# A change to a kernel

A Trainium2 kernel in Tile. Each change is traced through the code before it is run; then its result is given, and at the end why.

## The inputs

From the reference program:

~~~python
D_MODEL = 1024
BATCH = 1
SEQ = 512
DEPTH = 2
N_MIXERS = 2
CHUNK = 64
A_HEADS = 8
A_DK = 128
A_DV = 128
A_CONV = 5
A_W = A_HEADS * A_DK
A_VW = A_HEADS * A_DV
A_CONV_CH = 2 * A_W + A_VW
A_IN = 2 * A_W + 2 * A_VW + 4 * A_HEADS
B_HEADS = 4
B_DK = 128
B_DV = 256
B_RANK = 16
B_TAU = 16.0
B_KW = B_HEADS * B_DK
B_VW = B_HEADS * B_DV
B_IN = 2 * B_KW + 2 * B_VW + 2 * B_RANK
D_FF = 4 * D_MODEL
DEEPNORM_ALPHA = (2 * DEPTH) ** 0.25
DEEPNORM_BETA = (8 * DEPTH) ** -0.25
LN_EPS = 1e-5
RMS_EPS = 1e-6
N_A_LAYERS = (DEPTH + 1) // 2
N_B_LAYERS = DEPTH // 2
kernel_name = "hybrid_gdn_gla_deepnorm_encoder"
F32 = jnp.float32
_drawn_inputs = setup_inputs
def setup_inputs(seed: int = 0) -> dict:
    key = jax.random.key(seed)
    ks = jax.random.split(key, 20)
    nrm = jax.random.normal
    x = nrm(ks[0], (BATCH, SEQ, D_MODEL), F32)
    a_w_in = nrm(ks[1], (N_A_LAYERS, D_MODEL, A_IN), F32) * D_MODEL ** -0.5
    a_conv = nrm(ks[2], (N_A_LAYERS, A_CONV, A_CONV_CH), F32) * A_CONV ** -0.5
    a_alog = jnp.log(jax.random.uniform(ks[3], (N_A_LAYERS, 2, A_HEADS), F32, 1.0, 16.0))
    dt = jnp.exp(jax.random.uniform(ks[4], (N_A_LAYERS, 2, A_HEADS), F32, math.log(1e-3), math.log(1e-1)))
    a_dt_bias = dt + jnp.log(-jnp.expm1(-dt))
    a_norm_g = 1.0 + 0.02 * nrm(ks[5], (N_A_LAYERS, A_DV), F32)
    a_w_out = nrm(ks[6], (N_A_LAYERS, A_VW, D_MODEL), F32) * (A_VW ** -0.5 * DEEPNORM_BETA)
    b_w_in = nrm(ks[7], (N_B_LAYERS, D_MODEL, B_IN), F32) * D_MODEL ** -0.5
    b_gate_w2 = nrm(ks[8], (N_B_LAYERS, 2, B_RANK, B_KW), F32) * B_RANK ** -0.5
    b_gate_b = 0.1 * nrm(ks[9], (N_B_LAYERS, 2, B_KW), F32)
    b_norm_g = 1.0 + 0.02 * nrm(ks[10], (N_B_LAYERS, B_DV), F32)
    b_w_out = nrm(ks[11], (N_B_LAYERS, B_VW, D_MODEL), F32) * (B_VW ** -0.5 * DEEPNORM_BETA)
    ln1_g = 1.0 + 0.02 * nrm(ks[12], (DEPTH, D_MODEL), F32)
    ln1_b = 0.02 * nrm(ks[13], (DEPTH, D_MODEL), F32)
    mlp_w1 = nrm(ks[14], (DEPTH, D_MODEL, D_FF), F32) * D_MODEL ** -0.5
    mlp_w2 = nrm(ks[15], (DEPTH, D_FF, D_MODEL), F32) * (D_FF ** -0.5 * DEEPNORM_BETA)
    ln2_g = 1.0 + 0.02 * nrm(ks[16], (DEPTH, D_MODEL), F32)
    ln2_b = 0.02 * nrm(ks[17], (DEPTH, D_MODEL), F32)
    return {"x": x, "a_w_in": a_w_in, "a_conv": a_conv, "a_alog": a_alog, "a_dt_bias": a_dt_bias,
            "a_norm_g": a_norm_g, "a_w_out": a_w_out, "b_w_in": b_w_in, "b_gate_w2": b_gate_w2,
            "b_gate_b": b_gate_b, "b_norm_g": b_norm_g, "b_w_out": b_w_out, "ln1_g": ln1_g,
            "ln1_b": ln1_b, "mlp_w1": mlp_w1, "mlp_w2": mlp_w2, "ln2_g": ln2_g, "ln2_b": ln2_b}
def setup_inputs(seed=0):
    import zlib
    import numpy as np
    out = dict(_drawn_inputs(seed))
    spreads = {}
    factors = {'a_norm_g': 8.0, 'b_gate_b': 6.308, 'b_norm_g': 8.0}
    for name, (base, spread) in spreads.items():
        noise = np.random.default_rng([zlib.crc32(name.encode()), seed]).standard_normal(out[name].shape)
        drawn = base * np.exp(spread * noise) if base else spread * noise
        out[name] = __import__('jax').numpy.asarray(drawn.astype(out[name].dtype))
    for name, factor in factors.items():
        out[name] = (out[name] * factor).astype(out[name].dtype)
    return out
~~~

## The kernel

This version passes the check below. Parts that the changes do not touch are left out, as marked.

~~~python
import contextlib
import math
import numpy as np
import concourse.bass as bass
from concourse import mybir
from concourse.masks import make_identity
F32 = mybir.dt.float32
F32R = mybir.dt.float32r
BF16 = mybir.dt.bfloat16
F16 = mybir.dt.float16
AF = mybir.ActivationFunctionType
ALU = mybir.AluOpType
AX = mybir.AxisListType
PSUM = bass.MemoryType.PSUM
P = 128
S = 512
D = 1024
KT = D // P
NT = S // P
FF = 4096
ALPHA = 4.0 ** 0.25
LN_EPS = 1e-5
RMS_EPS = 1e-6
class Ctx:
    def __init__(self, tc, nc, pools):
        self.tc, self.nc = tc, nc
        self.const, self.big, self.wst, self.whl, self.small = pools
        nc_ = nc
        self.ident = self.const.tile([P, P], F32, name="ident")
        make_identity(nc_, self.ident[:, :])
        self.xth = self.xtl = self.xt = None
        self.dma_i = 0
        nc.scalar.preload_act_table_set("natural_log_exp_and_others")
    def dma(self, out, in_):
        self.dma_i += 1
        eng = self.nc.sync
        eng.dma_start(out, in_)
    def exp_ln_after(self, ins):
        with self.tc.issue_after(ins.ins):
            self.nc.scalar.preload_act_table_set("natural_log_exp_and_others")
    @contextlib.contextmanager
    def banks(self, **bufs):
        with contextlib.ExitStack() as es:
            self.psum = {tag: es.enter_context(self.tc.tile_pool(name="ps" + tag, bufs=n, space=PSUM))
                         for tag, n in bufs.items()}
            yield
    def bank(self, shape, dt, name, tag):
        return self.psum[tag].tile(list(shape), dt, name=name, tag=tag)
    def split(self, src, shape, pool=None):
        nc = self.nc
        if pool is None:
            hi = self.whl.tile(shape, F32R, name="wh", tag="wh")
            lo = self.whl.tile(shape, F32R, name="wl", tag="wl")
        else:
            hi = pool[0].tile(shape, F32R, name="wxh", tag="wxh", bufs=pool[1])
            lo = pool[0].tile(shape, F32R, name="wxl", tag="wxl", bufs=pool[1])
        nc.scalar.copy(hi, src)
        nc.vector.tensor_tensor(lo, src, hi.bitcast(F32), ALU.subtract)
        return hi, lo
    def wcols(self, w, c0, n=P, pool=None):
        st = self.wst.tile([P, KT, n], F32, name="wst", tag="wst")
        self.dma(st, w[:, c0:c0 + n].rearrange("(k p) n -> p k n", p=P))
        return self.split(st, [P, KT, n], pool)
    def wrows(self, w, r0, c0, pool=None):
        st = self.wst.tile([P, 2, 512], F32, name="wst", tag="wst")
        self.dma(st, w[r0:r0 + 2 * P, c0:c0 + 512].rearrange("(k p) n -> p k n", p=P))
        return self.split(st, [P, 2, 512], pool)
    def mm3(self, ps, ah, al, bh, bl, start, stop):
        mm = self.nc.tensor.matmul
        mm(ps, ah, bh, start=start, stop=False)
        mm(ps, ah, bl, start=False, stop=False)
        mm(ps, al, bh, start=False, stop=stop)
    def proj_cm(self, w, c0, tag, n=P, name="pj"):
        wh, wl = self.wcols(w, c0, n)
        ps = self.bank([P, S], F32, name=name, tag=tag)
        for k in range(KT):
            self.mm3(ps[:n, :], wh[:, k, :], wl[:, k, :], self.xth[:, k, :], self.xtl[:, k, :],
                     k == 0, k == KT - 1)
        return ps
    def proj_halves(self, specs):
        out = [self.bank([P, S], F32, name=name, tag=tag) for _, name, tag in specs]
        for hf in range(2):
            sl = slice(hf * 256, hf * 256 + 256)
            for ps, ((wh, wl), _, _) in zip(out, specs):
                n = wh.shape[-1]
                for k in range(KT):
                    self.mm3(ps[:n, sl], wh[:, k, :], wl[:, k, :], self.xth[:, k, sl], self.xtl[:, k, sl],
                             k == 0, k == KT - 1)
        return out
    def new_x(self):
        self.xth = self.big.tile([P, KT, S], F32R, name="xth", tag="xth")
        self.xtl = self.big.tile([P, KT, S], F32R, name="xtl", tag="xtl")
    def xpose(self, t, src, tags=("tp",)):
        nc = self.nc
        for q in range(2):
            ps = self.bank([P, 4, P], F32, name="tp", tag=tags[(2 * t + q) % len(tags)])
            for i in range(4):
                k = 4 * q + i
                nc.tensor.transpose(ps[:, i, :], src[:, k * P:(k + 1) * P], self.ident)
            hi = self.xth[:, 4 * q:4 * q + 4, t * P:(t + 1) * P]
            lo = self.xtl[:, 4 * q:4 * q + 4, t * P:(t + 1) * P]
            nc.scalar.copy(hi, ps)
            nc.vector.tensor_tensor(lo, ps, hi.bitcast(F32), ALU.subtract)
    def rsqrt(self, out, x, n, scale, eps):
        nc = self.nc
        v = self.small.tile([P, n], F32, name="rsv", tag="rsv")
        y = self.small.tile([P, n], F32, name="rsy", tag="rsy")
        t = self.small.tile([P, n], F32, name="rst", tag="rst")
        nc.vector.tensor_scalar(v, x, scale, eps, ALU.mult, ALU.add)
        nc.scalar.activation(y, v, AF.Ln)
        nc.scalar.activation(y, y, AF.Exp, scale=-0.5)
        nc.vector.tensor_tensor(t, y, y, ALU.mult)
        nc.vector.tensor_tensor(t, t, v, ALU.mult)
        nc.vector.tensor_scalar(t, t, -0.5, 1.5, ALU.mult, ALU.add)
        nc.vector.tensor_tensor(out, y, t, ALU.mult)
    def load_ln(self, g, b, tile):
        out = []
        for i in range(4):
            t = tile(i)
            src = (g, b)[i // 2]
            self.nc.gpsimd.dma_start(t, src[512 * (i % 2):512 * (i % 2) + 512].partition_broadcast(P))
            out.append(t)
        return out
    def layernorm(self, z, out, par, last=False):
        nc = self.nc
        st = self.small.tile([P, 2, 6], F32, name="bst", tag="bst")
        mv = self.small.tile([P, 2], F32, name="bmv", tag="bmv")
        rstd = self.small.tile([P, 1], F32, name="rstd", tag="rstd")
# ... lines 129 to 140 left out
    def new_xt(self):
        self.xt = [self.big.tile([P, D], F32, name=f"xt{t}", tag=f"xt{t}") for t in range(NT)]
    def xh(self, t):
        return [self.xt[t][:, 0:512], self.xt[t][:, 512:1024]]
    def out_part(self, w, ks, lhs, z, tag, hf):
        nc = self.nc
        ws = [self.wrows(w, k * P, hf * 512) for k in ks[::2]]
        for t in range(NT):
            ps = self.bank([P, 512], F32, name="oa", tag=tag)
            sl = slice(t * P, (t + 1) * P)
            for i, k in enumerate(ks):
                ah, al = lhs(k, sl)
                wh, wl = ws[i // 2]
                self.mm3(ps, ah, al, wh[:, i % 2, :], wl[:, i % 2, :], i == 0, i == len(ks) - 1)
            nc.vector.scalar_tensor_tensor(z[t][hf], z[t][hf], ALPHA, ps, ALU.mult, ALU.add)
# ... lines 156 to 171 left out
def mlp(c, w1, w2, g, b, out=None, extra=None):
    tc, nc = c.tc, c.nc
    G = 4
    GF = FF // G // P
    with c.banks(pj=2, ac=4, tp=2), tc.tile_pool(name="mlp", bufs=2) as pool:
        wx = (pool, 5)
        par = c.load_ln(g, b, lambda i: pool.tile([P, 512], F32, name=f"ln{i}", bufs=1))
        def act(ps, ah, al):
            r = pool.tile([P, S], F32, name="r", tag="r")
            nc.scalar.activation(r, ps, AF.Relu)
            nc.vector.tensor_tensor(r, r, r, ALU.mult)
            nc.scalar.copy(ah, r)
            nc.vector.tensor_tensor(al, r, ah.bitcast(F32), ALU.subtract)
        def first(gi):
            ah = pool.tile([P, GF, S], F32R, name="ah", tag="ah")
            al = pool.tile([P, GF, S], F32R, name="al", tag="al")
            f0 = 0
            if gi == 0:
                f0 = 4
                specs = [(c.wcols(w1, f * P, pool=wx if f == 3 else None), "pj", ("pj", "pj", "ac", "ac")[f]) for f in range(f0)]
                for f, ps in enumerate(c.proj_halves(specs)):
                    act(ps, ah[:, f, :], al[:, f, :])
            for f in range(f0, GF):
                act(c.proj_cm(w1, (gi * GF + f) * P, "pj"), ah[:, f, :], al[:, f, :])
            return ah, al
        def evac(gi, t, hf, ps):
            xs = c.xh(t)[hf]
            if gi == 0:
                nc.vector.scalar_tensor_tensor(xs, xs, ALPHA, ps, ALU.mult, ALU.add)
            else:
                nc.vector.tensor_tensor(xs, xs, ps, ALU.add)
        def second(gi, ah, al):
            for hf in range(2):
# ... lines 205 to 215 left out
        def last(gi, ah, al):
            ws = [c.wrows(w2, (gi * GF + 2 * (i % 4)) * P, i // 4 * 512, pool=wx if i >= 3 else None) for i in range(8)]
            if out is None:
                c.new_x()
            for t in range(NT):
# ... lines 221 to 228 left out
                if out is None:
                    c.xpose(t, c.xt[t])
                else:
                    nc.sync.dma_start(out[t * P:(t + 1) * P, :], c.xt[t])
        prev = first(0)
        if extra:
            extra(lambda: pool.tile([P, P], F32, name="tmp", tag="tmp", bufs=2))
# ... lines 236 to 240 left out
def load_x(c, x, tags):
    c.new_xt()
    c.new_x()
    for t in range(NT):
        c.dma(c.xt[t], x[t * P:(t + 1) * P, :])
    for t in range(NT):
        c.xpose(t, c.xt[t], tags)
def sel_masks(c, pool, tmp):
# ... lines 249 to 251 left out
    for w in (1, 2, 4, 8, 16, 32, 64, 128):
        f = tmp().rearrange("p (a b) -> p a b", b=w)
        nc.gpsimd.memset(f, 1.0)
        if w < P:
            nc.gpsimd.affine_select(out=f, in_=f, compare_op=ALU.is_ge, fill=0.0, base=0,
                                    pattern=[[-w, P // w], [0, w]], channel_multiplier=1)
            nc.gpsimd.affine_select(out=f, in_=f, compare_op=ALU.is_ge, fill=0.0, base=w - 1,
                                    pattern=[[w, P // w], [0, w]], channel_multiplier=-1)
        fl = f.rearrange("p a b -> p (a b)")
        if w != 2:
            m = pool.tile([P, P], mybir.dt.uint8, name=f"mu{w}", tag=f"mu{w}", bufs=1)
            if w == 1:
                nc.vector.tensor_copy(m, fl)
            else:
                nc.vector.tensor_tensor(m, fl, prev, ALU.subtract)
            out[w // 2] = m
        prev = fl
    return out
B_H, B_DV = 4, 256
class GlaConst:
    def __init__(self, c, pool, gate_b, norm_g, tmp):
        nc = c.nc
        self.masks = sel_masks(c, pool, tmp)
        self.gb = pool.tile([P, 2, B_H], F32, name="gb", bufs=1)
        nc.gpsimd.dma_start(self.gb, gate_b.rearrange("n (h p) -> p n h", p=P), allow_slow_non_contiguous=True)
        self.ngb = pool.tile([P, 2, B_H], F32, name="ngb", bufs=1)
        nc.gpsimd.tensor_scalar(self.ngb, self.gb, -1.0, None, ALU.mult)
        self.gbc = pool.tile([P, B_DV], F32, name="gbc", bufs=1)
        nc.gpsimd.dma_start(self.gbc, norm_g.partition_broadcast(P))
def gla(c, gc, w_in, gate_w2, w_out, ln_g, ln_b):
    tc, nc = c.tc, c.nc
    H = B_H
    with c.banks(pj=2, ac=4, tp=2), tc.tile_pool(name="gla", bufs=2) as pool:
        oth = pool.tile([P, KT, S], F32R, name="oth", tag="oth", bufs=1)
        otl = pool.tile([P, KT, S], F32R, name="otl", tag="otl", bufs=1)
        gst = c.wst.tile([P, KT, 48], F32, name="gst", tag="wst")
        nc.vector.memset(gst, 0.0)
        base = 2 * H * P + 2 * H * B_DV
        for d in range(2):
            c.dma(gst[:, :, 32 * d:32 * d + 16], w_in[:, base + 16 * d:base + 16 * d + 16].rearrange("(k p) n -> p k n", p=P))
        gwh, gwl = c.split(gst, [P, KT, 48])
        specs = [((gwh, gwl), "gps", "ac")]
        specs += [(c.wcols(w_in, c0), nm, "pj") for c0, nm in ((0, "pjq"), (H * P, "pjk"))]
        gps, *qk0 = c.proj_halves(specs)
        glh = pool.tile([48, S], F32R, name="glh", tag="glh", bufs=1)
        gll = pool.tile([48, S], F32R, name="gll", tag="gll", bufs=1)
        nc.scalar.copy(glh, gps[:48, :])
        nc.vector.tensor_tensor(gll, gps[:48, :], glh.bitcast(F32), ALU.subtract)
        w2f = c.wst.tile([48, S], F32, name="w2f", tag="wst")
        nc.vector.memset(w2f, 0.0)
        for d in range(2):
            c.dma(w2f[32 * d:32 * d + 16, :], gate_w2[d])
        w2h = pool.tile([48, S], F32R, name="w2h", tag="w2h", bufs=1)
        w2l = pool.tile([48, S], F32R, name="w2l", tag="w2l", bufs=1)
        nc.scalar.copy(w2h, w2f)
        nc.vector.tensor_tensor(w2l, w2f, w2h.bitcast(F32), ALU.subtract)
        par = c.load_ln(ln_g, ln_b, lambda i: pool.tile([P, 512], F32, name=f"ln{i}", bufs=1))
        g = (glh, gll, w2h, w2l, gc.gb, gc.ngb, gc.gbc)
# ... lines 310 to 313 left out
        for h in range(H):
            heads[h].mix()
            if h + 1 < H:
                heads[h + 1].project()
            else:
                for hf in range(2):
                    c.out_part(w_out, list(range(2 * h)), lhs, z, "pj", hf)
# ... lines 321 to 323 left out
def gla_vr(c, pool, w_in, c0, name):
    parts = []
    for q in range(2):
        st = c.wst.tile([P, 4, B_DV], F32, name="wst", tag="wst")
# ... lines 328 to 331 left out
        ps = c.bank([P, 2, B_DV], F32, name=name, tag="pj")
# ... lines 333 to 340 left out
class GlaHead:
    def __init__(self, c, pool, h, w_in, gates, masks, oth, otl):
        self.c, self.pool, self.h, self.w_in = c, pool, h, w_in
        self.gates, self.masks, self.oth, self.otl = gates, masks, oth, otl
    def t2(self, name, bufs=2):
        return self.pool.tile([P, S], F32, name=name, tag=name, bufs=bufs)
    def project(self, qk=None):
        c, pool, h, w_in = self.c, self.pool, self.h, self.w_in
        V, A = c.nc.vector, c.nc.scalar
        H = B_H
        glh, gll, w2h, w2l, gb, ngb, gbc = self.gates
        self.A = []
        for d in range(2):
            ps = c.bank([P, S], F32, name="lg", tag="ac")
            rows = slice(32 * d, 32 * d + 16)
            c.mm3(ps, w2h[rows, h * P:(h + 1) * P], w2l[rows, h * P:(h + 1) * P], glh[rows, :], gll[rows, :], True, True)
            e = self.t2("ge", 1)
            A.activation(e, ps, AF.Abs, bias=gb[:, d, h:h + 1])
            A.activation(e, e, AF.Exp, scale=-1.0)
            A.activation(e, e, AF.Ln, bias=1.0)
            r = self.t2("gr", 1)
            A.activation(r, ps, AF.Relu, bias=ngb[:, d, h:h + 1], scale=-1.0)
            V.tensor_tensor(r, r, e, ALU.add)
            a = self.t2(f"a{d}")
            A.activation(a, r, AF.Exp, scale=-1.0 / 16.0)
            self.A.append(a)
        qps = qk[0] if qk else c.proj_cm(w_in, h * P, "pj", name="pjq")
        self.q = self.t2("q")
        A.mul(self.q, qps, float(P) ** -0.5)
        kps = qk[1] if qk else c.proj_cm(w_in, H * P + h * P, "pj", name="pjk")
        self.k = self.t2("k")
        A.copy(self.k, kps)
        self.v = pool.tile([P, NT, B_DV], F32, name="v", tag="v", bufs=2)
        for i, ps in enumerate(gla_vr(c, pool, w_in, 2 * H * P + h * B_DV, "pjv")):
            A.copy(self.v[:, 2 * i:2 * i + 2, :], ps)
        self.sr = sr = pool.tile([P, NT, B_DV], F32, name="sr", tag="sr", bufs=2)
        for i, ps in enumerate(gla_vr(c, pool, w_in, 2 * H * P + H * B_DV + h * B_DV, "pjr")):
            last = A.activation(sr[:, 2 * i:2 * i + 2, :], ps, AF.Silu)
        c.exp_ln_after(last)
        c.nc.gpsimd.tensor_tensor(sr, sr, gbc.unsqueeze(1).to_broadcast([P, NT, B_DV]), ALU.mult)
    def mix(self):
        c, pool, q, k, v = self.c, self.pool, self.q, self.k, self.v
        V, A, T, G = c.nc.vector, c.nc.scalar, c.nc.tensor, c.nc.gpsimd
        t2 = self.t2
        PF, SB = self.A
        SF, PB = t2("SF", 1), t2("PB", 1)
        c.nc.gpsimd.memset(SF, 1.0)
        c.nc.gpsimd.memset(PB, 1.0)
        sc = pool.tile([P, NT, P], F32, name="sc", tag="sc", bufs=1)
        def blk(t, s):
            return t.rearrange("p (b two s) -> p b two s", two=2, s=s)
        def score(kh, qh):
            ps = c.bank([P, NT, P], F32, name="scp", tag="ac")
            for n in range(NT):
                sl = slice(n * P, (n + 1) * P)
                T.matmul(ps[:, n, :], kh[:, sl], qh[:, sl], start=True, stop=True)
            return ps
        def bm(s):
            return self.masks[s].unsqueeze(1).to_broadcast([P, NT, P])
        k2 = t2("kh")
        A.mul(k2, k, 2.0)
        s = 1
        while s < P:
            qh = t2("qh")
            V.tensor_tensor(blk(qh, s)[:, :, 1, :], blk(q, s)[:, :, 1, :], blk(PF, s)[:, :, 1, :], ALU.mult)
            V.tensor_tensor(blk(qh, s)[:, :, 0, :], blk(q, s)[:, :, 0, :], blk(SB, s)[:, :, 0, :], ALU.mult)
            if s > 1:
                kh = t2("kh")
                V.tensor_tensor(blk(kh, s)[:, :, 0, :], blk(k, s)[:, :, 0, :], blk(SF, s)[:, :, 0, :], ALU.mult)
                V.tensor_tensor(blk(kh, s)[:, :, 1, :], blk(k, s)[:, :, 1, :], blk(PB, s)[:, :, 1, :], ALU.mult)
            else:
                kh = k
            ps = score(kh, qh)
            if s == 1:
                A.copy(sc, ps)
                V.copy_predicated(sc, bm(0), score(k2, q))
            else:
                V.copy_predicated(sc, bm(s), ps)
            nb = S // (2 * s)
            def bc(t, half, idx):
                return blk(t, s)[:, :, half, idx:idx + 1].to_broadcast([P, nb, s])
            G.tensor_tensor(blk(SF, s)[:, :, 0, :], blk(SF, s)[:, :, 0, :], bc(PF, 1, s - 1), ALU.mult)
            G.tensor_tensor(blk(PB, s)[:, :, 1, :], blk(PB, s)[:, :, 1, :], bc(SB, 0, 0), ALU.mult)
# ... lines 424 to 426 left out
        def kdec(t, name):
            kd = t2("qh")
            V.tensor_tensor(kd, k, t, ALU.mult)
            ps = c.bank([P, NT, P], F32, name="kdp", tag="ac")
            for n in range(NT):
                T.transpose(ps[:, n, :], kd[:, n * P:(n + 1) * P], c.ident)
            o = pool.tile([P, NT, P], F32, name=name, tag=name, bufs=1)
            A.copy(o, ps)
            return o
        states = []
        for d, (dec, tot) in enumerate(((SF, lambda n: PF[:, n * P + P - 1:n * P + P]), (PB, lambda n: SB[:, n * P:n * P + 1]))):
            kd = kdec(dec, f"kdt{d}")
            st = {}
            order = list(range(NT)) if d == 0 else list(range(NT))[::-1]
            cur = None
            for n, nx in zip(order[:-1], order[1:]):
                ps = c.bank([P, B_DV], F32, name="stp", tag="ac")
                T.matmul(ps, kd[:, n, :], v[:, n, :], start=True, stop=True)
                nw = pool.tile([P, B_DV], F32, name=f"st{d}", tag=f"st{d}", bufs=3)
                if cur is None:
                    A.copy(nw, ps)
                else:
                    V.scalar_tensor_tensor(nw, cur, tot(n), ps, ALU.mult, ALU.add)
                st[nx] = cur = nw
            states.append(st)
        qd = []
        for d, t in enumerate((PF, SB)):
            x = t2("kh")
            V.tensor_tensor(x, q, t, ALU.mult)
            qd.append(x)
        self.ss = c.small.tile([P, NT], F32, name="ss", tag="ss")
        self.ob = []
        for n in range(NT):
            sl = slice(n * P, (n + 1) * P)
            ops = c.bank([P, B_DV], F32, name="op", tag="ac")
            mm = [(sc[:, n, :], v[:, n, :])] + [(qd[d][:, sl], states[d][n]) for d in range(2) if n in states[d]]
            for i, (l, r) in enumerate(mm):
                T.matmul(ops, l, r, start=i == 0, stop=i == len(mm) - 1)
            o = pool.tile([P, B_DV], F32, name="o", tag="o", bufs=4)
            A.copy(o, ops)
            sq = pool.tile([P, B_DV], F32, name="sq", tag="sq", bufs=1)
            A.activation(sq, o, AF.Square, accum_out=self.ss[:, n:n + 1])
            self.ob.append(o)
    def finish(self):
        c, h = self.c, self.h
        V, A, T = c.nc.vector, c.nc.scalar, c.nc.tensor
        rs = c.small.tile([P, NT], F32, name="rs", tag="rs")
        c.rsqrt(rs, self.ss, NT, 1.0 / B_DV, RMS_EPS)
        for n, o in enumerate(self.ob):
            V.scalar_tensor_tensor(o, o, rs[:, n:n + 1], self.sr[:, n, :], ALU.mult, ALU.mult)
        for i in range(2):
            ps = c.bank([P, NT, P], F32, name="otp", tag="tp")
            for n in range(NT):
                T.transpose(ps[:, n, :], self.ob[n][:, i * P:(i + 1) * P], c.ident)
            hi = self.oth[:, 2 * h + i, :].rearrange("p (n t) -> p n t", n=NT)
            lo = self.otl[:, 2 * h + i, :].rearrange("p (n t) -> p n t", n=NT)
            A.copy(hi, ps)
            V.tensor_tensor(lo, ps, hi.bitcast(F32), ALU.subtract)
A_H = 8
NEG = -1e30
class GdnConst:
    def __init__(self, c, pool, w_in, a_log, dt_bias, conv_w, norm_g):
        nc = c.nc
        G, V = nc.gpsimd, nc.vector
        def f32t(name):
            return pool.tile([P, P], F32, name=name, tag="cf", bufs=2)
        def tri(fwd, strict, fill_keep, fill_drop, out):
            t = f32t("tri")
            G.memset(t, fill_keep)
            G.affine_select(out=t, in_=t, compare_op=ALU.is_gt if strict else ALU.is_ge, fill=fill_drop, base=0,
                            pattern=[[1 if fwd else -1, P]], channel_multiplier=-1 if fwd else 1)
            V.tensor_copy(out, t)
        self.cum = [pool.tile([P, P], F32, name=f"cum{d}", bufs=1) for d in range(2)]
        self.mi = [pool.tile([P, P], BF16, name=f"mi{d}", bufs=1) for d in range(2)]
        self.ms = [pool.tile([P, P], BF16, name=f"ms{d}", bufs=1) for d in range(2)]
        for d in range(2):
            tri(d == 0, False, 1.0, 0.0, self.cum[d])
            tri(d == 0, False, 0.0, NEG, self.mi[d])
            tri(d == 0, True, 0.0, NEG, self.ms[d])
        self.ones = pool.tile([P, P], F32, name="ones", bufs=1)
        V.memset(self.ones, 1.0)
        self.idb = pool.tile([P, P], BF16, name="idb", bufs=1)
        V.tensor_copy(self.idb, c.ident)
        self.idh = pool.tile([P, P], F16, name="idh", bufs=1)
        V.tensor_copy(self.idh, c.ident)
        self.same8 = pool.tile([P, P], F16, name="same8", bufs=1)
        self.off = {}
        prev = None
        for w in (8, 16, 32, 64):
            f = f32t("blk")
            G.memset(f, 1.0)
            fv = f.rearrange("p (a b) -> p a b", b=w)
            G.affine_select(out=fv, in_=fv, compare_op=ALU.is_ge, fill=0.0, base=0,
                            pattern=[[-w, P // w], [0, w]], channel_multiplier=1)
            G.affine_select(out=fv, in_=fv, compare_op=ALU.is_ge, fill=0.0, base=w - 1,
                            pattern=[[w, P // w], [0, w]], channel_multiplier=-1)
            if w == 8:
                V.tensor_copy(self.same8, f)
            else:
                m = pool.tile([P, P], F16, name=f"off{w // 2}", bufs=1)
# ... lines 527 to 530 left out
        for s in (8, 16, 32, 64):
            self.pz[s] = pool.tile([P, 2 * NT, P], F16, name=f"pz{s}", bufs=1)
            G.memset(self.pz[s], 0.0)
        ic = f32t("ic")
        V.tensor_reduce(ic[:, :8], c.ident.rearrange("p (b c) -> p c b", c=8), AX.X, ALU.add)
        self.ic = pool.tile([P, 8], F16, name="icc", bufs=1)
        V.tensor_copy(self.ic, ic[:, :8])
        sf = pool.tile([12, 4, P], F32, name="self", tag="E", bufs=2)
        G.memset(sf, 0.0)
        for s in range(3):
            G.affine_select(out=sf, in_=sf, compare_op=ALU.not_equal, fill=1.0, base=-4 * s,
                            pattern=[[-1, 4], [0, P]], channel_multiplier=1)
        self.sel = pool.tile([12, 4, P], BF16, name="sel", bufs=1)
        V.tensor_copy(self.sel, sf)
        cw = pool.tile([120, P], F32, name="cw0", tag="cf", bufs=2)
        nc.scalar.dma_start(cw, conv_w.rearrange("k (t p) -> (k t) p", p=P))
        ps = c.bank([P, P], F32, name="cwp", tag="tp")
        nc.tensor.transpose(ps[:, :120], cw, c.ident[:120, :120])
        self.cw = pool.tile([P, 5, 24], F32, name="cw", bufs=1)
        V.tensor_copy(self.cw, ps[:, :120].rearrange("p (k t) -> p k t", k=5))
        self.ng = pool.tile([P, 1], F32, name="ng", bufs=1)
        nc.scalar.dma_start(self.ng, norm_g.unsqueeze(1), allow_slow_non_contiguous=True)
        M = 4 * A_H
        st = c.wst.tile([P, KT, M], F32, name="bst", tag="wst")
        b0 = 4 * A_H * P
        c.dma(st, w_in[:, b0:b0 + M].rearrange("(k p) n -> p k n", p=P))
        bia = pool.tile([P, 2 * A_H], F32, name="bia", bufs=1)
        coef = pool.tile([P, 2 * A_H], F32, name="coef", bufs=1)
        G.dma_start(bia, dt_bias.rearrange("d h -> (d h)").partition_broadcast(P))
        G.dma_start(coef, a_log.rearrange("d h -> (d h)").partition_broadcast(P))
        nc.scalar.activation(coef, coef, AF.Exp)
        wh, wl = c.split(st, [P, KT, M])
        ps = c.bank([P, S], F32, name="bap", tag="pj")
        for k in range(KT):
            c.mm3(ps[:M, :], wh[:, k, :], wl[:, k, :], c.xth[:, k, :], c.xtl[:, k, :], k == 0, k == KT - 1)
        yr = pool.tile([M, S], F32, name="yr", tag="at", bufs=1)
        nc.scalar.copy(yr, ps[:M, :])
        tps = c.bank([P, NT, P], F32, name="gtp", tag="tp")
        for n in range(NT):
            nc.tensor.transpose(tps[:, n, :M], yr[:, n * P:(n + 1) * P], c.ident[:M, :M])
        def row(name, tag=None, bufs=1):
            return pool.tile([P, NT, M], F32, name=name, tag=tag or name, bufs=bufs)
        def bc(t):
            return t.unsqueeze(1).to_broadcast([P, NT, 2 * A_H])
        y = row("gy")
        V.tensor_scalar(y[:, :, 0:16], tps[:, :, 0:16], -1.0, None, ALU.mult)
        V.tensor_tensor(y[:, :, 16:32], tps[:, :, 16:32], bc(bia), ALU.add)
        e = row("ge", "on", 2)
        nc.scalar.activation(e, y, AF.Abs)
        nc.scalar.activation(e, e, AF.Exp, scale=-1.0)
        dn = row("gd", "on", 2)
        V.tensor_scalar(dn, e, 2.0, None, ALU.add)
        V.reciprocal(dn, dn)
        V.tensor_tensor(e, e, dn, ALU.mult)
        V.tensor_tensor(dn, e, e, ALU.mult)
        pl = row("gl", "E", 2)
        V.tensor_scalar(pl, dn, 2.0 / 17, 2.0 / 15, ALU.mult, ALU.add)
        for n in (13, 11, 9, 7, 5, 3, 1):
            V.tensor_tensor(pl, pl, dn, ALU.mult)
            V.tensor_scalar(pl, pl, 2.0 / n, None, ALU.add)
        V.tensor_tensor(pl, pl, e, ALU.mult)
        V.scalar_tensor_tensor(y, y, 0.0, pl, ALU.max, ALU.add)
        V.tensor_scalar(y, y, -1.0, None, ALU.mult)
        V.tensor_tensor(y[:, :, 16:32], y[:, :, 16:32], bc(coef), ALU.mult)
        self.lnb = y[:, :, 0:16].rearrange("p n (d h) -> p n d h", d=2)
        self.beta = pool.tile([P, NT, 2, 8], F32, name="beta", bufs=1)
        nc.scalar.activation(self.beta, self.lnb, AF.Exp)
        gps = c.bank([P, 4, NT, 8], F32, name="gcp", tag="ac")
        for d in range(2):
            src = y[:, :, 16 + 8 * d:24 + 8 * d]
            nc.tensor.matmul(gps[:, d, :, :], self.cum[d], src, start=True, stop=True)
            nc.tensor.matmul(gps[:, 2 + d, :, :], self.ones, src, start=True, stop=True)
        self.gc = pool.tile([P, NT, 2, 8], F32, name="gc", bufs=1)
        self.tot = pool.tile([P, NT, 2, 8], F32, name="tot", bufs=1)
# ... lines 605 to 607 left out
        self.egl = pool.tile([P, NT, 2, 8], F32, name="egl", bufs=1)
        nc.scalar.activation(self.egl, self.tot, AF.Exp)
def gdn(c, w_in, conv_w, a_log, dt_bias, norm_g, w_out, ln_g, ln_b, x):
    tc, nc = c.tc, c.nc
    with c.banks(pj=2, ac=3, ch=2, tp=1), tc.tile_pool(name="gdn", bufs=1) as pool:
        load_x(c, x, ("ac", "ch", "tp"))
        g = GdnConst(c, pool, w_in, a_log, dt_bias, conv_w, norm_g)
        hi = [c.big.tile([P, 2, S], F32R, name=f"oh{t}", tag=f"xt{t}") for t in range(NT)]
        lo = [pool.tile([P, S], F32R, name="ol", tag="ol", bufs=A_H) for h in range(A_H)]
# ... lines 617 to 619 left out
        def load_z(hf, tiles):
            for t in range(NT):
                z[t][hf] = tiles[t]
                c.dma(tiles[t], x[t * P:(t + 1) * P, 512 * hf:512 * hf + 512])
        def tiles(spec):
            out = []
            for tag, n, two in spec:
                tl = pool.tile([P, 2, S] if two else [P, S], F32, name="z", tag=tag, bufs=n)
                out += [tl[:, 0, :], tl[:, 1, :]] if two else [tl]
            return out
        for i in range(A_H + 2):
            old, mid, new = (heads[j] if 0 <= j < A_H else None for j in (i - 2, i - 1, i))
            if old:
                old.recur()
# ... lines 634 to 639 left out
            if i == A_H:
                load_z(0, tiles((("kq", 3, True), ("sq", 1, True))))
                c.out_part(w_out, list(range(6)), lhs, z, "pj", 0)
            if i == A_H + 1:
                load_z(1, tiles((("kq", 3, True), ("v", 2, False), ("at", 1, False))))
                c.out_part(w_out, list(range(6)), lhs, z, "pj", 1)
                par = c.load_ln(ln_g, ln_b, lambda j: pool.tile([P, S], F32, name="lnp", tag=("ath", "atl", "a8", "o16")[j]))
# ... lines 647 to 651 left out
class GdnHead:
    def __init__(self, c, pool, g, h, w_in, ohi, olo):
        self.c, self.pool, self.g, self.h, self.w_in, self.ohi, self.olo = c, pool, g, h, w_in, ohi, olo
    def t2(self, name, bufs, dt=F32):
        return self.pool.tile([P, NT, P], dt, name=name, tag=name, bufs=bufs)
    def t8(self, name, bufs):
        return self.pool.tile([P, 2 * NT, P], F16, name=name, tag=name, bufs=bufs)
    def bank(self, name, dt=F32, shape=(P, NT, P), tag="ac"):
        return self.c.bank(shape, dt, name, tag)
    def kc(self, n):
        return self.kq[:, 0, n * P:(n + 1) * P]
    def qc(self, n):
        return self.kq[:, 1, n * P:(n + 1) * P]
    def gate(self):
        c = self.c
        zps = c.proj_cm(self.w_in, (3 * A_H + self.h) * P, "pj", name="pjz")
        self.sz = self.pool.tile([P, S], F32, name="sz", tag="sz", bufs=1)
        c.exp_ln_after(c.nc.scalar.activation(self.sz, zps, AF.Silu))
    def project(self, gated):
        c, pool, g, h = self.c, self.pool, self.g, self.h
        V, A, T = c.nc.vector, c.nc.scalar, c.nc.tensor
        self.kq = kq = pool.tile([P, 2, S], F32, name="kq", tag="kq", bufs=3)
        self.v = pool.tile([P, S], F32, name="v", tag="v", bufs=2)
        for i, ci in enumerate((A_H + h, h, 2 * A_H + h)):
            ps = c.proj_cm(self.w_in, ci * P, "pj", name="pj" + "kqv"[i])
            a = kq[:, i, :] if i < 2 else self.v
            A.mul(a, ps, g.cw[:, 2, ci:ci + 1])
            for k in (0, 1, 3, 4):
                d = k - 2
                lo, hi = max(0, -d), S - max(0, d)
                V.scalar_tensor_tensor(a[:, lo:hi], ps[:, lo + d:hi + d], g.cw[:, k, ci:ci + 1], a[:, lo:hi],
                                       ALU.mult, ALU.add)
        A.activation(kq, kq, AF.Silu)
        last = A.activation(self.v, self.v, AF.Silu)
        if gated:
            gated.gate()
        else:
            c.exp_ln_after(last)
        ssp = self.bank("ssp", shape=(P, 2, NT), tag="tp")
        sq = pool.tile([P, 2, S], F32, name="sq", tag="sq", bufs=1)
        A.activation(sq, kq, AF.Square)
        for i in range(2):
            for n in range(NT):
                T.matmul(ssp[:, i, n:n + 1], sq[:, i, n * P:(n + 1) * P], g.ones[:, 0:1], start=True, stop=True)
        lnr = c.small.tile([P, 2, NT], F32, name="lnr", tag="lnr")
        V.tensor_scalar(lnr, ssp, 1e-6, None, ALU.add)
        A.activation(lnr, lnr, AF.Ln)
        V.tensor_scalar(lnr[:, 0, :], lnr[:, 0, :], -0.5, None, ALU.mult)
        V.tensor_scalar(lnr[:, 1, :], lnr[:, 1, :], -0.5, -0.5 * math.log(P), ALU.mult, ALU.add)
        rw = c.small.tile([P, NT, 4], F32, name="rw", tag="rw")
        self.cj = cj = c.small.tile([P, NT, 4], F32, name="cj", tag="cj")
        gc, lnb = g.gc[:, :, :, h], g.lnb[:, :, :, h]
        rk = lnr[:, 0, :].unsqueeze(2).to_broadcast([P, NT, 2])
        rq = lnr[:, 1, :].unsqueeze(2).to_broadcast([P, NT, 2])
        V.tensor_tensor(rw[:, :, 0:2], gc, rk, ALU.add)
        V.tensor_tensor(rw[:, :, 2:4], gc, rq, ALU.add)
        V.tensor_tensor(cj[:, :, 0:2], rk, gc, ALU.subtract)
        V.tensor_tensor(cj[:, :, 2:4], cj[:, :, 0:2], lnb, ALU.add)
        neg = c.small.tile([P, NT, 2], F32, name="neg", tag="neg")
        A.activation(neg, rw[:, :, 0:2], AF.Exp)
        V.tensor_scalar(neg, neg, -1.0, None, ALU.mult)
        kds = c.small.tile([P, NT, 2], F32, name="kds", tag="kds")
        V.tensor_tensor(kds, cj[:, :, 0:2], g.tot[:, :, :, h], ALU.add)
        A.activation(kds, kds, AF.Exp)
        V.tensor_tensor(kds, kds, g.beta[:, :, :, h], ALU.mult)
        self.neg, self.kds = neg, kds
        rs = c.small.tile([P, NT, 12], BF16, name="rsp", tag="rsp")
        r1 = c.small.tile([P, NT, 4], F32, name="r1", tag="r1")
        V.tensor_copy(rs[:, :, 0:4], rw)
        V.tensor_tensor(r1, rw, rs[:, :, 0:4], ALU.subtract)
        V.tensor_copy(rs[:, :, 4:8], r1)
        V.tensor_tensor(r1, r1, rs[:, :, 4:8], ALU.subtract)
        V.tensor_copy(rs[:, :, 8:12], r1)
        rtp = self.bank("rtp", BF16, tag="tp")
        for n in range(NT):
            T.transpose(rtp[:12, n, :], rs[:, n, :], g.idb)
        self.rt = pool.tile([12, S], BF16, name="rt", tag="rt", bufs=2)
        A.copy(self.rt, rtp[:12, :, :].rearrange("p n i -> p (n i)"))
    def expo(self, ri, cj, mask):
        T, A, g = self.c.nc.tensor, self.c.nc.scalar, self.g
        ps = self.bank("ep")
        T.matmul(ps, g.sel[:, ri, :], self.rt, start=True, stop=False)
        T.matmul(ps, g.idb, mask.unsqueeze(1).to_broadcast([P, NT, P]), start=False, stop=True)
        e = self.t2("E", 2)
        for n in range(NT):
            A.activation(e[:, n, :], ps[:, n, :], AF.Exp, bias=self.cj[:, n, cj:cj + 1])
        return e
    def solve(self):
        c, pool, g, h = self.c, self.pool, self.g, self.h
        V, A, T, G = c.nc.vector, c.nc.scalar, c.nc.tensor, c.nc.gpsimd
        U = 2 * NT
        t8 = self.t8
        ath, atl = t8("ath", 1), t8("atl", 1)
        kk = self.bank("kk")
        for n in range(NT):
            T.matmul(kk[:, n, :], self.kc(n), self.kc(n), start=True, stop=True)
        for d in range(2):
            e = self.expo(d, 2 + d, g.ms[d])
            at = self.t2("at", 1)
            V.tensor_tensor(at, kk, e, ALU.mult)
            us = slice(d * NT, (d + 1) * NT)
            A.copy(ath[:, us, :], at)
            G.tensor_tensor(atl[:, us, :], at, ath[:, us, :], ALU.subtract)
        def masked(m, name, eng):
            t = t8(name, 1)
            eng.tensor_tensor(t, ath, m.unsqueeze(1).to_broadcast([P, U, P]), ALU.mult)
            return t
        a8 = masked(g.same8, "a8", V)
        aoff = {s: masked(g.off[s], f"o{s}", G) for s in (8, 16, 32)}
        aoff[64] = ath
        icb = g.ic.unsqueeze(1).to_broadcast([P, U, 8])
        dc = None
        for it in range(7):
            ps = self.bank("hp", shape=(P, U, 8))
            for u in range(U):
                T.matmul(ps[:, u, :], a8[:, u, :], g.ic if dc is None else dc[:, u, :], start=True, stop=True)
            nd = pool.tile([P, U, 8], F16, name="dc", tag="dc", bufs=2)
            V.tensor_tensor(nd, icb, ps, ALU.subtract)
            dc = nd
        dd = t8("Dd", 1)
        V.tensor_tensor(dd.rearrange("p u (b c) -> p u b c", c=8),
                        dc.unsqueeze(2).to_broadcast([P, U, 16, 8]),
                        g.same8.rearrange("p (b c) -> p b c", c=8).unsqueeze(1).to_broadcast([P, U, 16, 8]), ALU.mult)
        xp = self.bank("xp", F16, (P, U, P))
        for u in range(U):
# ... lines 777 to 779 left out
        def half(t, s, i):
            return t.rearrange("p u (b two s) -> p u b two s", two=2, s=s)[:, :, :, i, :]
        def prod(lhs, rhs, s, i):
            for d in range(2):
                us = slice(d * NT, (d + 1) * NT)
                ps = self.bank("lv", shape=(P, NT, 64 // s, s))
                r = half(rhs[:, us, :], s, i ^ d)
                for n in range(NT):
                    T.matmul(ps[:, n, :, :], lhs[:, d * NT + n, :], r[:, n], start=True, stop=True)
                yield us, i ^ d, ps
        for s in (8, 16, 32):
# ... lines 791 to 799 left out
        pd = g.pz[64]
        row = lambda i: slice(64 * i, 64 * i + 64)
        for us, i, ps in prod(ath, dd, 64, 0):
            A.mul(pd[row(1 - i), us, row(i)], ps[row(1 - i), :, 0, :], -1.0)
        od = list(prod(xd, pd, 64, 0))
        ox = list(prod(pd, xd, 64, 1))
        for us, i, ps in od:
            V.tensor_copy(dd[row(1 - i), us, row(i)], ps[row(1 - i), :, 0, :])
        for us, i, ps in ox:
            A.copy(xd[row(1 - i), us, row(i)], ps[row(1 - i), :, 0, :])
        rr = t8("a8", 1)
        V.tensor_tensor(rr, g.idh.unsqueeze(1).to_broadcast([P, U, P]), dd, ALU.subtract)
        for d in range(2):
            us = slice(d * NT, (d + 1) * NT)
            ps = self.bank("nw")
            for n in range(NT):
                u = d * NT + n
                T.matmul(ps[:, n, :], ath[:, u, :], dd[:, u, :], start=True, stop=False)
                T.matmul(ps[:, n, :], atl[:, u, :], dd[:, u, :], start=False, stop=True)
            V.tensor_tensor(rr[:, us, :], rr[:, us, :], ps, ALU.subtract)
        self.xf = pool.tile([P, U, P], F32, name="xf", tag="xf", bufs=2)
        for d in range(2):
            us = slice(d * NT, (d + 1) * NT)
            ps = self.bank("nw")
            for n in range(NT):
                u = d * NT + n
                T.matmul(ps[:, n, :], rr[:, u, :], xd[:, u, :], start=True, stop=True)
            V.tensor_tensor(self.xf[:, us, :], xd[:, us, :], ps, ALU.add)
        qk = self.bank("qk")
        for n in range(NT):
            T.matmul(qk[:, n, :], self.kc(n), self.qc(n), start=True, stop=True)
        self.qke, self.qd = [], []
        for d in range(2):
            ps = self.bank("ep")
            T.matmul(ps, g.sel[:, 2 + d, :], self.rt, start=True, stop=True)
            e = self.t2("E", 2)
            A.activation(e, ps, AF.Exp)
            t = self.t2("qd", 2)
            V.tensor_tensor(t, self.kq[:, 1, :].rearrange("p (n i) -> p n i", n=NT), e, ALU.mult)
            self.qd.append(t)
            e = self.expo(2 + d, d, g.mi[d])
            t = self.t2("qke", 2)
            V.tensor_tensor(t, qk, e, ALU.mult)
            self.qke.append(t)
        out = []
        for src, nm in ((self.kq[:, 0, :], "kt"), (self.v, "vt")):
            ps = self.bank("ktp", tag="tp")
            for n in range(NT):
                T.transpose(ps[:, n, :], src[:, n * P:(n + 1) * P], c.ident)
            t = self.t2(nm, 2)
            A.copy(t, ps)
            out.append(t)
        self.kt, self.vt = out
    def recur(self):
        c, pool, g, h = self.c, self.pool, self.g, self.h
        V, A, T = c.nc.vector, c.nc.scalar, c.nc.tensor
        states, vns = [{}, {}], [{}, {}]
        cur = [None, None]
        for step in range(NT):
            for d in range(2):
                n = step if d == 0 else NT - 1 - step
                if cur[d] is None:
                    r = self.vt[:, n, :]
                else:
                    m1 = self.bank("m1", shape=(P, P), tag="ch")
                    T.matmul(m1, self.kc(n), cur[d], start=True, stop=True)
                    r = pool.tile([P, P], F32, name="r", tag="r", bufs=3)
                    V.scalar_tensor_tensor(r, m1, self.neg[:, n, d:d + 1], self.vt[:, n, :], ALU.mult, ALU.add)
                m2 = self.bank("m2", shape=(P, P), tag="ch")
                T.matmul(m2, self.xf[:, d * NT + n, :], r, start=True, stop=True)
                states[d][n] = cur[d]
                if step < NT - 1:
                    vd = pool.tile([P, P], F32, name="vd", tag="vd", bufs=3)
                    A.mul(vd, m2, self.kds[:, n, d:d + 1])
                vn = pool.tile([P, P], F32, name="vn", tag="vn", bufs=9)
                A.mul(vn, m2, g.beta[:, n, d, h:h + 1])
                vns[d][n] = vn
                if step < NT - 1:
                    m3 = self.bank("m3", shape=(P, P), tag="ch")
                    T.matmul(m3, self.kt[:, n, :], vd, start=True, stop=True)
                    sn = pool.tile([P, P], F32, name="sn", tag="sn", bufs=12)
                    if cur[d] is None:
                        V.tensor_copy(sn, m3)
                    else:
                        V.scalar_tensor_tensor(sn, cur[d], g.egl[:, n, d, h:h + 1], m3, ALU.mult, ALU.add)
                    cur[d] = sn
        self.op = op = self.bank("op", tag="ch")
        for n in range(NT):
            mm = [(self.qke[d][:, n, :], vns[d][n]) for d in range(2)]
            mm += [(self.qd[d][:, n, :], states[d][n]) for d in range(2) if states[d][n] is not None]
            for i, (l, r) in enumerate(mm):
                T.matmul(op[:, n, :], l, r, start=i == 0, stop=i == len(mm) - 1)
    def finish(self):
        c, pool, g, op = self.c, self.pool, self.g, self.op
        V, A, T = c.nc.vector, c.nc.scalar, c.nc.tensor
        sq = pool.tile([P, NT, P], F32, name="osq", tag="on", bufs=2)
        A.activation(sq, op, AF.Square)
        ss = c.small.tile([P, NT], F32, name="oss", tag="ss")
        V.tensor_reduce(ss, sq, AX.X, ALU.add)
        rs_ = c.small.tile([P, NT], F32, name="ors", tag="rs")
        c.rsqrt(rs_, ss, NT, 1.0 / P, RMS_EPS)
        on = self.t2("on", 2)
        V.tensor_tensor(on, op, rs_.unsqueeze(2).to_broadcast([P, NT, P]), ALU.mult)
        otp = self.bank("otp", tag="ch")
        for n in range(NT):
            T.transpose(otp[:, n, :], on[:, n, :], c.ident)
        p = pool.tile([P, S], F32, name="p", tag="on", bufs=2)
# ... lines 907 to 909 left out
_INS = ["x", "a_w_in", "a_conv", "a_alog", "a_dt_bias", "a_norm_g", "a_w_out", "b_w_in", "b_gate_w2",
        "b_gate_b", "b_norm_g", "b_w_out", "ln1_g", "ln1_b", "mlp_w1", "mlp_w2", "ln2_g", "ln2_b"]
def body(tc, nc, a, out):
    with contextlib.ExitStack() as es:
        def pool(name, bufs, **kw):
            return es.enter_context(tc.tile_pool(name=name, bufs=bufs, **kw))
# ... lines 916 to 919 left out
        with tc.tile_pool(name="gcst", bufs=1) as gp:
# ... lines 921 to 925 left out
def kernel(**inputs):
    import concourse.bacc as bacc
    import concourse.tile as tile
    from concourse.bass_utils import run_bass_kernel_spmd
    nc = bacc.Bacc("TRN2", target_bir_lowering=False, num_devices=1)
    arrays, aps = {}, {}
    for name in _INS:
        v = np.ascontiguousarray(inputs[name])
        arrays[f"in_{name}"] = v
        aps[name] = nc.dram_tensor(f"in_{name}", v.shape, mybir.dt.from_np(v.dtype), kind="ExternalInput").ap()
    out = nc.dram_tensor("out_0", (1, S, D), F32, kind="ExternalOutput").ap()
# ... lines 937 to 941 left out
~~~

## The check

Each version is built for the chip and then run in the instruction-level simulator with its race detector on. The run must end, and the outputs must be finite and agree with the reference within bounds. A version can fail by a data race, a semaphore race, a deadlock, NaN or inf, wrong values, a read of memory that it has not written, or a refusal by the build. The simulator fills memory that was never written with NaN and refuses most reads of bytes that still belong to an earlier tile. Tile gives a tile its slot at its first write; tiles of one tag take their slots in the order in which the code first writes them, while other ready work may be reordered; a deadlock over slots is found when the kernel is built.

## Change 1, to the kernel above

~~~diff
--- before.py
+++ after.py
@@ -727,15 +727,19 @@
             T.transpose(rtp[:12, n, :], rs[:, n, :], g.idb)
         self.rt = pool.tile([12, S], BF16, name="rt", tag="rt", bufs=2)
         A.copy(self.rt, rtp[:12, :, :].rearrange("p n i -> p (n i)"))
-    def expo(self, ri, cj, mask):
-        T, A, g = self.c.nc.tensor, self.c.nc.scalar, self.g
+    def expo(self, ps, d, cj, strict):
+        nc, g = self.c.nc, self.g
+        m = (g.ms if strict else g.mi)[d]
+        e = self.t2("E", 2)
+        nc.gpsimd.tensor_tensor(e, m.unsqueeze(1).to_broadcast([P, NT, P]),
+                                self.cj[:, :, cj:cj + 1].to_broadcast([P, NT, P]), ALU.add)
+        nc.vector.tensor_tensor(e, e, ps, ALU.add)
+        nc.scalar.activation(e, e, AF.Exp)
+        return e
+    def row(self, ri):
         ps = self.bank("ep")
-        T.matmul(ps, g.sel[:, ri, :], self.rt, start=True, stop=False)
-        T.matmul(ps, g.idb, mask.unsqueeze(1).to_broadcast([P, NT, P]), start=False, stop=True)
-        e = self.t2("E", 2)
-        for n in range(NT):
-            A.activation(e[:, n, :], ps[:, n, :], AF.Exp, bias=self.cj[:, n, cj:cj + 1])
-        return e
+        self.c.nc.tensor.matmul(ps, self.g.sel[:, ri, :], self.rt, start=True, stop=True)
+        return ps
     def solve(self):
         c, pool, g, h = self.c, self.pool, self.g, self.h
         V, A, T, G = c.nc.vector, c.nc.scalar, c.nc.tensor, c.nc.gpsimd
@@ -746,7 +750,7 @@
         for n in range(NT):
             T.matmul(kk[:, n, :], self.kc(n), self.kc(n), start=True, stop=True)
         for d in range(2):
-            e = self.expo(d, 2 + d, g.ms[d])
+            e = self.expo(self.row(d), d, 2 + d, True)
             at = self.t2("at", 1)
             V.tensor_tensor(at, kk, e, ALU.mult)
             us = slice(d * NT, (d + 1) * NT)
@@ -830,14 +834,13 @@
             T.matmul(qk[:, n, :], self.kc(n), self.qc(n), start=True, stop=True)
         self.qke, self.qd = [], []
         for d in range(2):
-            ps = self.bank("ep")
-            T.matmul(ps, g.sel[:, 2 + d, :], self.rt, start=True, stop=True)
+            ps = self.row(2 + d)
             e = self.t2("E", 2)
             A.activation(e, ps, AF.Exp)
             t = self.t2("qd", 2)
             V.tensor_tensor(t, self.kq[:, 1, :].rearrange("p (n i) -> p n i", n=NT), e, ALU.mult)
             self.qd.append(t)
-            e = self.expo(2 + d, d, g.mi[d])
+            e = self.expo(ps, d, d, False)
             t = self.t2("qke", 2)
             V.tensor_tensor(t, qk, e, ALU.mult)
             self.qke.append(t)
~~~

### Trace

1. Diff in order.
 - Hunk 1 replaces `expo(ri, cj, mask)` with `expo(ps, d, cj, strict)`. The mask matmul through `g.idb` goes, as do the four biased Exp calls per tile. In their place are one GpSimd add into `e` (tag `E`), one VectorE add of `ps` and one ScalarE Exp over [128, 4, 128]. A method `row(ri)` takes the bank `ep` (tag `ac`) and runs one matmul into it.
 - Hunk 2, in `solve`: the first loop calls `self.expo(self.row(d), d, 2 + d, True)`.
 - Hunk 3: the last loop takes `ps = self.row(2 + d)`, uses it for `A.activation(e, ps, AF.Exp)`, and passes the same `ps` to `self.expo(ps, d, d, False)`. One `ep` bank per d replaces two.

2. Indices, first loop. The old call was `expo(d, 2 + d, g.ms[d])`: row d, column 2+d of `cj`, strict mask d. The new call gives row(d), cj=2+d, and strict True selects `g.ms[d]`. For d=0 that is row 0, column 2, `ms[0]`; for d=1 it is row 1, column 3, `ms[1]`. Both agree with the old calls.

3. Indices, last loop. The old call was `expo(2 + d, d, g.mi[d])`. The new one passes row 2+d through `ps`, column d, and `g.mi[d]`. The Exp for `qd` also used row 2+d, with no mask in its bank, so sharing is arithmetically sound only if the old second bank equalled row 2+d plus mask. It did: its first matmul used `g.sel[:, ri, :]` with ri = 2+d.

4. Is the mask added in the right orientation? The old matmul with the identity as stationary operand gives identity.T @ mask, so element [p, n, i] received mask[p, i]. The new operand `m.unsqueeze(1).to_broadcast([P, NT, P])` also reads m[p, i] for each n. The old bias at (p, n) was `self.cj[:, n, cj:cj + 1]`. The new `self.cj[:, :, cj:cj + 1].to_broadcast([P, NT, P])` widens [128, 4, 1] over the last dim, so the value at (p, n, i) is cj[p, n, column]. Same sum.

5. Numbers. On a kept element m is 0.0, so `e` is cj exactly, then cj + ps in fp32, which is what the ACTIVATE's affine formed. On a dropped element, about -1e30 plus cj rounds to -1e30, ps changes nothing, and Exp is 0 as before. No infinity is formed before the Exp, since -1e30 fits both bf16 and fp32. The row values come from three bf16 pieces summed by the matmul, unchanged.

6. Are the operands legal? The GpSimd add reads `m` (BF16, SBUF) and `cj` (F32, SBUF) and writes `e` (F32, SBUF); none is PSUM. Mixed widths on that engine stand in `G.tensor_tensor(atl[:, us, :], at, ath[:, us, :], ALU.subtract)`, and a stepped `to_broadcast` operand stands in the GLA `G.tensor_tensor(... bc(PF, 1, s - 1) ...)`. The VectorE add has one PSUM input, `ps`, below the limit of one tensor input from PSUM in the Trainium skill's PSUM page. Its output overlaps `e` element for element, not shifted, and a two-source op has no split-halves mode.

7. Who writes each byte before it is read? The GpSimd add covers all 512 columns of `e`; VectorE then adds to all 512; ScalarE reads and writes all 512; `at` or `qke` reads after that. The `ep` bank is filled by a matmul of [12, 128] by [12, 512], 512 fp32 columns, one full bank, with `start=True`. Its stop moved to the same instruction because the second matmul is gone. `self.cj` and `self.rt` are still set in `project` before `solve`.

8. Does `row` collide? `solve` has a local `row = lambda i: slice(64 * i, 64 * i + 64)`, while the calls use `self.row`, an attribute lookup. The local never shadows it, and no printed line sets `self.row` on a GdnHead.

9. The shared bank has two readers: ScalarE Exp for `qd`, and VectorE's add. The old code gave each reader its own bank. Nothing in the data orders them: the VectorE add needs `e` from GpSimd, not the ScalarE result. Can they read one bank at once? The Trainium skill's PSUM page says a ScalarE read with a VectorE read on one bank and quadrant collides. Under Tile, accesses by two engines to one bank of one tensor are serialized, read pairs included, and both reads name the one tile `ps`. The generated wait closes this.

10. Bank slots. Tag `ac` has 3. In the last loop `qk` holds one; d=0 takes `ep`, d=1 takes another: three in all. In the first loop `kk`, row(0), row(1) also make three. Later `hp` takes whichever is freed. Each `ep` is released by its VectorE add, whose inputs are an `E` tile and the bank, neither of which depends on a later `ac` tile.

11. Slots of `E`, 2 buffers. Code order of first writes per head: expo d=0, expo d=1, then Exp a0, expo b0, Exp a1, expo b1. a1 waits for a0, freed by the `qd` product. b1 waits for b0, freed by the `qke` product, which needs `qk` and the Exp of b0. Could the shared bank close a loop? For d=1 the bank is freed after a1's Exp and b1's add; both wait only on d=0 products already computable with d=0's bank. No edge goes from d=0 to d=1's bank, so no cycle forms. `qd` and `qke` keep 2 buffers and the same two writes per head.

12. GpSimd neighbours: the add for d=1 may precede or follow `atl` of d=0; they share no bytes. `at` with 1 buffer is rewritten only after the d=0 `atl` reader. The chain GpSimd, VectorE, ScalarE over `e` crosses engines at every link, and Tile's semaphores order each one. In-place writes add no tile.

13. Space: no new tag or larger tile. `g.idb` remains in use for the transposes in `project`. The left-out parts of `solve` and `finish` print no call of `expo`, and nothing is guessed there.

14. Weighing: no fault was found. The riskiest new access is the pair of readers of one `ep` bank by ScalarE and VectorE, closed by Tile's ordering of same-bank accesses within a tensor. The forecast is that the version runs to the end and agrees with the reference.

Verdict before the run: it passes the check (chance of passing: 90 in 100).

### Result

The version passed the check.

## Why change 1 passed

A near version produced NaN or inf:

~~~text
NonfiniteError: dt.float32@ep_4493_set:[[512, 128], [1, 128]]_acted has 446 nonfinite elements, 2.72216796875%
~~~

From that version to this one:

~~~diff
--- before.py
+++ after.py
@@ -484,4 +484,5 @@
             V.tensor_tensor(lo, ps, hi.bitcast(F32), ALU.subtract)
 A_H = 8
+NEG = -1e30
 class GdnConst:
     def __init__(self, c, pool, w_in, a_log, dt_bias, conv_w, norm_g):
@@ -490,9 +491,17 @@
         def f32t(name):
             return pool.tile([P, P], F32, name=name, tag="cf", bufs=2)
+        def tri(fwd, strict, fill_keep, fill_drop, out):
+            t = f32t("tri")
+            G.memset(t, fill_keep)
+            G.affine_select(out=t, in_=t, compare_op=ALU.is_gt if strict else ALU.is_ge, fill=fill_drop, base=0,
+                            pattern=[[1 if fwd else -1, P]], channel_multiplier=-1 if fwd else 1)
+            V.tensor_copy(out, t)
         self.cum = [pool.tile([P, P], F32, name=f"cum{d}", bufs=1) for d in range(2)]
-        for d, t in enumerate(self.cum):
-            G.memset(t, 1.0)
-            G.affine_select(out=t, in_=t, compare_op=ALU.is_ge, fill=0.0, base=0,
-                            pattern=[[1 - 2 * d, P]], channel_multiplier=2 * d - 1)
+        self.mi = [pool.tile([P, P], BF16, name=f"mi{d}", bufs=1) for d in range(2)]
+        self.ms = [pool.tile([P, P], BF16, name=f"ms{d}", bufs=1) for d in range(2)]
+        for d in range(2):
+            tri(d == 0, False, 1.0, 0.0, self.cum[d])
+            tri(d == 0, False, 0.0, NEG, self.mi[d])
+            tri(d == 0, True, 0.0, NEG, self.ms[d])
         self.ones = pool.tile([P, P], F32, name="ones", bufs=1)
         V.memset(self.ones, 1.0)
@@ -720,10 +729,11 @@
         A.copy(self.rt, rtp[:12, :, :].rearrange("p n i -> p (n i)"))
     def expo(self, ps, d, cj, strict):
-        A, G = self.c.nc.scalar, self.c.nc.gpsimd
+        nc, g = self.c.nc, self.g
+        m = (g.ms if strict else g.mi)[d]
         e = self.t2("E", 2)
-        for n in range(NT):
-            A.activation(e[:, n, :], ps[:, n, :], AF.Exp, bias=self.cj[:, n, cj:cj + 1])
-        G.affine_select(out=e, in_=e, compare_op=ALU.is_gt if strict else ALU.is_ge, fill=0.0, base=0,
-                        pattern=[[0, NT], [1 - 2 * d, P]], channel_multiplier=2 * d - 1)
+        nc.gpsimd.tensor_tensor(e, m.unsqueeze(1).to_broadcast([P, NT, P]),
+                                self.cj[:, :, cj:cj + 1].to_broadcast([P, NT, P]), ALU.add)
+        nc.vector.tensor_tensor(e, e, ps, ALU.add)
+        nc.scalar.activation(e, e, AF.Exp)
         return e
     def row(self, ri):
~~~

The fragile place is the exponent on dropped elements. Row term plus `cj` there lies on the side of the triangle where the decay difference can turn positive, so Exp can overflow fp32. In this version `nc.gpsimd.tensor_tensor(e, m..., self.cj..., ALU.add)` puts about -1e30 there, `nc.vector.tensor_tensor(e, e, ps, ALU.add)` leaves it unchanged, and only then does `nc.scalar.activation(e, e, AF.Exp)` run, giving 0. The kernel before the change did the same by a mask matmul into `ps`.

The near version ran `A.activation(e[:, n, :], ps[:, n, :], AF.Exp, bias=...)` on unmasked values and dropped them afterwards with `G.affine_select`. The message names the activation of an `ep` bank over [128, 128], one `n` slice: 446 of 16384 is 2.72216796875%. That the 446 are dropped elements is likely; the message gives no positions. The later select would have overwritten them, but the checker stops at the Exp; what the output would then have been is not run.

The deciding rule is from code and message: where the exponent on dropped elements can overflow, the mask, or another bound on the exponent, must enter before Exp, since the message shows that the result of this Exp is itself checked for finiteness.

On a chip. No chip run of this version is shown, and a pass in the simulator leaves that open.

The trace in hindsight. Step 5 decided it: it follows a dropped element through both adds and reaches Exp with -1e30. It does not say that without the mask the exponent overflows, which is what the near version's run shows.

Step 6 is false in "below the limit of one tensor input from PSUM": the VectorE add has one PSUM input, `ps`, which is exactly at the limit of one, and legal.

The rest recounts: three `ac` banks in each loop, six first writes of `E` per head, 512 fp32 columns in a bank. Step 13 touches left-out lines of `solve` and `finish` and says so. The pass settles, for the simulator, the shared `ep` bank of step 9 and the slots of steps 10 and 11.

To carry over. When a mask moves around an Exp whose exponent can overflow on dropped elements, check that they get their large negative term, or another bound on the exponent, before the Exp: a select afterwards alone leaves an overflow as an intermediate, which this check refuses.
